# A change to a kernel

A Trainium2 kernel in raw Bass. Each change is traced through the code before it is run; then its result is given, and at the end why.

## The inputs

From the reference program:

~~~python
D_MODEL = 1024
BATCH = 1
SEQ = 1024
DEPTH = 2
GRID_W = 64
CTX_LEN = 256
N_EVEN = (DEPTH + 1) // 2
N_ODD = DEPTH // 2
N_MOD = 6
EPS = 1e-6
POOL_WINDOWS = (2, 4, 8, 16)
N_POOL = 4
POOL_GROUP = 3 * D_MODEL // 16
POOL_WIDTH = N_POOL * POOL_GROUP
FOURIER_WIDTH = D_MODEL // 4
AB_WIDTH = POOL_WIDTH + FOURIER_WIDTH
HEAD_DIM = 64
N_Q_HEADS = D_MODEL // 128
N_KV_HEADS = N_Q_HEADS // 4
GQA_GROUP = N_Q_HEADS // N_KV_HEADS
WINDOW = 128
BLOCK = 128
ROPE_THETA = 10000.0
RWKV_HEADS = D_MODEL // 128
RWKV_WIDTH = RWKV_HEADS * HEAD_DIM
DECAY_LORA = 64
AAA_LORA = 64
GATE_LORA = 128
GN_EPS = 64e-5
ATT_WIDTH = N_Q_HEADS * HEAD_DIM
KV_WIDTH = N_KV_HEADS * HEAD_DIM
CD_SIZES = (ATT_WIDTH, KV_WIDTH, KV_WIDTH, 3 * RWKV_WIDTH, DECAY_LORA, AAA_LORA, GATE_LORA)
CD_WIDTH = 2560
CD_OUT = ATT_WIDTH + RWKV_WIDTH
D_FF = 2816
kernel_name = 'hybrid_pool_fourier_swa_rwkv7_dit'
~~~

The reference program's inputs, by name, type and shape:

~~~text
x: float32 [1, 1024, 1024]
c: float32 [1, 1024]
ctx: float32 [1, 256, 1024]
c_ctx: float32 [1024]
ada_w: float32 [2, 1024, 6144]
ada_b: float32 [2, 6144]
norm1: float32 [2, 1024]
norm2: float32 [2, 1024]
ffn_up: float32 [2, 1024, 5632]
ffn_conv: float32 [2, 3, 5632]
ffn_down: float32 [2, 2816, 1024]
ab_w_in: float32 [1, 1024, 1024]
pool_w: float32 [1, 4, 192, 192]
pool_scale: float32 [1, 768]
fourier_w: float32 [1, 256, 256]
ab_w_out: float32 [1, 1024, 1024]
cd_w_in: float32 [1, 1024, 2560]
q_norm: float32 [1, 64]
k_norm: float32 [1, 64]
attn_sink: float32 [1, 8]
rwkv_conv: float32 [1, 3, 1536]
rwkv_w0: float32 [1, 2, 512]
rwkv_w2: float32 [1, 2, 64, 512]
rwkv_a0: float32 [1, 2, 512]
rwkv_a2: float32 [1, 2, 64, 512]
rwkv_k_k: float32 [1, 512]
rwkv_k_a: float32 [1, 512]
rwkv_r_k: float32 [1, 8, 64]
rwkv_lnx_w: float32 [1, 512]
rwkv_lnx_b: float32 [1, 512]
rwkv_g_up: float32 [1, 128, 512]
cd_w_out: float32 [1, 1024, 1024]
~~~

## The kernel

This version passes the check below. Parts that the changes do not touch are left out, as marked.

~~~python
import numpy as np
import concourse.bass as bass
from concourse import mybir
ALU = mybir.AluOpType
ACT = mybir.ActivationFunctionType
AX = mybir.AxisListType
F32 = mybir.dt.float32
F32R = mybir.dt.float32r
P = 128
D = 1024
KT = D // P
SEQ = 1024
CTX = 256
NT = SEQ + CTX
# ... lines 15 to 33 left out
class Kernel:
    def __init__(self, nc, a, out):
# ... lines 36 to 57 left out
        self.ones = place("ones", [P, P], F32)
        self.eye = place("eye", [P, P], F32)
        self.eye2 = place("eye2", [P, P // 2], F32)
        self.epsc = place("epsc", [P, 2], F32)
# ... lines 62 to 65 left out
        self.ps = nc.psum_tensor("ps", [P, 2, 4, 512], F32).__enter__()
    def place(self, name, shape, dt, at=None):
# ... lines 68 to 94 left out
        self.K, self.dram, self.nblk = K, dram, nblk
# ... lines 96 to 107 left out
    def divide_one(self, pool, raw, slot, nth, turn, to=None):
        K = self.K
# ... lines 110 to 116 left out
    mm = None
    w = slice(sub * P, (sub + 1) * P)
    for n, (wt, x) in enumerate([(K.whi, xhi), (K.whi, xlo), (K.wlo, xhi)]):
        for c, (at, width) in enumerate(cols):
# ... lines 121 to 123 left out
def bank_cols(K, slot, cols=COLS):
# ... lines 125 to 132 left out
        mm = pe.matmul(bank[32 * j:32 * j + 32, :], K.cond[:, k, :], piece[:, i * 512:(i + 1) * 512],
                       start=k == 0, stop=k == KT - 1)
# ... lines 135 to 137 left out
        mm = pe.transpose(bank[:, b * P:(b + 1) * P], row[:, b * P:(b + 1) * P], K.eye[:, :])
# ... lines 139 to 141 left out
    bias = K.S("ada_b")[:, layer * 48 + t:layer * 48 + t + 16]
# ... lines 143 to 146 left out
def gains_of(dve, K, n, conds=(0, 1)):
    part = 1 if n % 2 == 0 else 4
    g = K.S("norm").rearrange("p (n k) -> p n k", n=4)
    for c in conds:
        ins = dve.scalar_tensor_tensor(K.gs[:, n, :, c], K.mod[:, n // 2, part * KT:(part + 1) * KT, c],
                                       1.0, g[:, n, :], ALU.add, ALU.mult)
    return ins
class NormStream:
    CHUNKS = [(0, 512, 0), (512, 512, 0), (1024, 256, 1)]
# ... lines 156 to 158 left out
        self.K, self.n = K, n
        tag = f"ns{n}"
        self.acc = K.place(f"{tag}_acc", [P, NT], F32, at=at)
        self.sq = K.place(f"{tag}_sq", [P, 2, NT], F32, at=at + 5120)
# ... lines 163 to 180 left out
        K = self.K
        if m >= 3:
            act.wait_ge(self.acc_done, m - 2)
        to = self.acc[:, :] if m == 0 else self.sq[:, m % 2, :]
# ... lines 185 to 191 left out
        at, w, _ = self.CHUNKS[c]
# ... lines 193 to 200 left out
        at, w, _ = self.CHUNKS[c]
# ... lines 202 to 205 left out
        at, w, _ = self.CHUNKS[c]
# ... lines 207 to 210 left out
        at, w, _ = self.CHUNKS[c]
# ... lines 212 to 218 left out
        at, w, _ = self.CHUNKS[c]
# ... lines 220 to 230 left out
        at, w, _ = self.CHUNKS[c]
# ... lines 232 to 244 left out
        at, w, _ = self.CHUNKS[c]
# ... lines 246 to 250 left out
        at, w, _ = self.CHUNKS[c]
# ... lines 252 to 263 left out
        mm = pe.matmul(K.ps[:, slot, c, 0:width], wt[:, s, w], x[:, k, at:at + width],
                       start=start and n == 0, stop=stop and n == 2)
    return mm
class TokenNorm(NormStream):
    def __init__(self, K, n, n_chunks, added, t_at=None):
        self.K, self.n, self.added = K, n, added
# ... lines 270 to 273 left out
        self.sq = K.place(f"{tag}_sq", [P, 2, 512], F32, at=K.t_at + 2048)
# ... lines 275 to 281 left out
        at, w, _ = self.CHUNKS[c]
# ... lines 283 to 289 left out
        to = self.accs[c % 2][:, 0:w] if m == 0 else self.sq[:, m % 2, 0:w]
# ... lines 291 to 321 left out
    K.za = K.place("za", [P, 6, PW], F32, at=K.s_at)
    K.zb = K.place("zb", [P, 2, NT], F32, at=K.s_at + 4 * 6 * PW)
    za = K.za
    norm = NormStream(K, 0, K.s_at)
    row = K.place("ada_row0", [P, 512], F32, at=K.s_at + 28672)
    mats = K.place("dft_mats", [P, 3, 2, 256], F32, at=K.s_at + 24 * PW)
    win = K.place("pool_win", [P, 2, SEQ + 16], F32, at=K.ring_at)
    K.dft_g = K.place("dft_g", [P, 2, 512], F32, at=K.ring_at + 8320)
# ... lines 330 to 562 left out
    for c, (at, n) in enumerate(segs):
        ins = dve.scalar_tensor_tensor(K.h[:, m, at:at + n], bank_cols(K, slot)[:, at:at + n],
                                       K.part(layer, part, m, c), K.h[:, m, at:at + n], ALU.mult, ALU.add)
# ... lines 566 to 568 left out
        self.K, self.dram, self.layer, self.y_dram = K, dram, layer, y_dram
# ... lines 570 to 583 left out
        K = self.K
# ... lines 585 to 588 left out
        at = SEQ + (k % 2) * P
        return (K.uhi, K.ulo)[part][:, 4 * (m - 3 - self.n_side) + k // 2, at:at + P]
    def block(self, part, m):
        K = self.K
# ... lines 593 to 608 left out
        K = self.K
# ... lines 610 to 618 left out
        at, w, _ = self.chunks[c]
# ... lines 620 to 624 left out
        K = self.K
        at, w, _ = self.chunks[c]
# ... lines 627 to 630 left out
        K = self.K
        at, w, _ = self.chunks[c]
# ... lines 633 to 652 left out
        K, norm = self.K, self.norm
# ... lines 654 to 656 left out
        for c, (at, w, cond) in enumerate(self.chunks):
# ... lines 658 to 694 left out
    for at, n in segs:
# ... lines 696 to 705 left out
        self.K = K
# ... lines 707 to 740 left out
        K, W, norm = self.K, self.W, self.norm
        for c, (at, w) in enumerate(COLS[:2]):
# ... lines 743 to 765 left out
        K, norm, st, rc = self.K, self.norm, self.st, self.K.S("rconv")
# ... lines 767 to 812 left out
        K, norm, st, rc = self.K, self.norm, self.st, self.K.S("rconv")
# ... lines 814 to 827 left out
        self.K = K
# ... lines 829 to 841 left out
        at = 96 + (4 * e + r if r < 4 else 32 + 8 * e + 2 * (r - 4))
        col = self.K.mod.rearrange("p l t c -> p (l t c)")[:, bass.ds(at, 1)]
# ... lines 844 to 852 left out
        K = self.K
        bias = K.S("ada_b")[:, 48:96]
# ... lines 855 to 861 left out
def ffn_phase(K, tag, dram, layer, cols, segs, y_dram=None, out=None):
# ... lines 863 to 883 left out
        at = tap0 + t * 44 + (q % 2) * FT + q // 2 + 2 * g
# ... lines 885 to 1071 left out
            def activation(own, g, par, f):
                dve.wait_ge(conv_done, 4 * g + 2 * f + 2)
                dve.wait_ge(silu_done, 2 * g + f + 1)
                own.link(dve.tensor_tensor(cv[:, 1, 0:n_tok], cv[:, 1, 0:n_tok], cv[:, 0, 0:n_tok], ALU.mult))
                if not is_early(g) and f == 0:
                    dve.wait_ge(down_done, 8 * (g - 1))
                own.link(dve.tensor_copy(K.act_hi[:, par, f, 0:n_tok], cv[:, 1, 0:n_tok]))
                dve.tensor_tensor(K.act_lo[:, par, f, 0:n_tok], cv[:, 1, 0:n_tok],
                                  K.act_hi[:, par, f, 0:n_tok], ALU.subtract).then_inc(act_ready, 1)
# ... lines 1081 to 1124 left out
def pool_fourier_phase(K):
    nc, a = K.nc, K.a
    za, zb = K.za, K.zb
    HALF = SEQ // 2
# ... lines 1129 to 1264 left out
def attention_phase(K):
# ... lines 1266 to 1269 left out
    at = [K.u_at]
# ... lines 1271 to 1304 left out
    sq = K.place("att_sq", [P, NT + 2 * SEQ], F32, at=K.ring_at)
    rotq = K.place("att_rot_q", [P, P], F32, at=K.ring_at + 13312)
    eye = K.place("att_eye", [P, P], F32R, at=K.ring_at + 13824)
# ... lines 1308 to 1311 left out
    S = lambda n: K.sem("att_" + n)
    k_in, aux_in, tab_in, v_in, sink_in = [S(x) for x in ("k_in", "aux_in", "tab_in", "v_in", "sink_in")]
# ... lines 1314 to 1317 left out
        S(x) for x in ("factor", "normed", "turned", "cos", "sin", "roped")]
# ... lines 1319 to 1321 left out
        S(x) for x in ("scored", "maxed", "topped", "exp", "ds", "es", "den", "rden")]
    p_turned, p_act, p_dve, pv_done, rs_done, y_done = [
        S(x) for x in ("p_turned", "p_act", "p_dve", "pv", "rs", "y")]
    stored = [S("stored0"), S("stored1")]
    CHUNKS = [(2, 0, 512), (2, SEQ, CTX), (0, 0, 512), (1, 0, 512), (2, 512, 512), (0, 512, 512), (1, 512, 512)]
# ... lines 1327 to 1330 left out
    bank = lambda n: K.ps[:, n // 4, n % 4, :]
# ... lines 1332 to 1348 left out
    def chunk(c):
        x, col, w = CHUNKS[c % 7]
# ... lines 1351 to 1376 left out
    with nc.Block() as block:
        @block.sync
        def _(sp):
            def load_k(g):
                for half in range(2):
                    sp.dma_start(X[64 * half:64 * half + 64, 0:NT], K.z[4][64 * g:64 * g + 64, :]).then_inc(k_in, 16)
# ... lines 1383 to 1406 left out
        def _(pool):
            def cos_part(c):
                g, x, col, w = chunk(c)
# ... lines 1410 to 1419 left out
            def low_of(c, blocks):
                g, x, col, w = chunk(c)
# ... lines 1422 to 1461 left out
        def _(pe):
# ... lines 1463 to 1469 left out
            def factors(c):
                g, x, col, w = chunk(c)
# ... lines 1472 to 1477 left out
            def turn(c):
                g, x, col, w = chunk(c)
# ... lines 1480 to 1628 left out
        def _(act):
            def square(g, x):
                if x == 2:
                    act.wait_ge(k_in, 32 * (g + 1))
# ... lines 1633 to 1637 left out
                act.activation(sq[:, r], X[:, r], ACT.Square).then_inc(x_square, 1)
            def root(g, which, o):
                act.wait_ge(sums_done, 4 if g else which + 1)
                c0, c1 = ((0, 10), (10, 26))[which]
                act.activation(rms[:, g, c0:c1, :], o[:, 2 * c0:2 * c1].rearrange("p (t h) -> p t h", h=2), ACT.Sqrt,
                               bias=K.epsc[:, which:which + 1], scale=1.0 if which else 1.0 / 64).then_inc(root_done, 1)
            def high(c):
                g, x, col, w = chunk(c)
# ... lines 1646 to 1650 left out
                if x == 2:
                    act.copy(khi[:, g, col:col + w], X[:, r]).then_inc(k_hi, 1)
                    return
                if g == 1:
                    act.wait_ge(scored, 16 if col == 0 else 32)
                for hh in range(2):
                    q = slice(64 * hh, 64 * hh + 64)
                    act.copy(qs[q, 2 * x + hh, col:col + w], X[q, r]).then_inc(q_hi, 1)
# ... lines 1659 to 1663 left out
            def exponents(b, h):
# ... lines 1665 to 1669 left out
                act.activation(Pb[:, s, h, 0:W], s_ps(n)[:, 0:W], ACT.Exp, bias=ntop[:, s, h:h + 1],
                               scale=rms[:, g, 10 + 8 * (h // 2) + i, h % 2:h % 2 + 1],
# ... lines 1672 to 1734 left out
        def _(dve):
            def norm(c):
                g, x, col, w = chunk(c)
# ... lines 1738 to 1740 left out
            def rope(c):
                g, x, col, w = chunk(c)
# ... lines 1743 to 1752 left out
            def low_of(c):
                g, x, col, w = chunk(c)
# ... lines 1755 to 1810 left out
            dve.tensor_copy(eye[:, :], K.eye[:, :]).then_inc(consts, 1)
# ... lines 1812 to 1849 left out
CL = 64
# ... lines 1851 to 1853 left out
DECAY = float(np.exp(-0.5))
PAIRS = 4
TILES = PAIRS * TOK
RGROUPS = TILES // 2
LV = 5
NS = 3
GAP = 5
STAGES = 5 + 2 * LV
GN_EPS = 64e-5
class Rwkv:
    def __init__(self, K):
        self.K = K
        self.at, self.low = K.u_at, K.w_at
        keep, low = self.keep, self.low_keep
# ... lines 1868 to 1885 left out
        self.S = keep("S", [P, 2, 2, CL])
        self.k_in = keep("k_in", [P, 2, 256])
# ... lines 1888 to 1891 left out
        self.ta = keep("ta", [P, 2, 256])
        self.kk2 = keep("kk2", [P, 256])
# ... lines 1894 to 1896 left out
        self.kk = keep("kk", [P, 256])
        self.km = keep("km", [P, 2, 256])
        self.bp = keep("bp", [P, 256])
        self.one = keep("one", [P, 2, 256])
        self.yc = keep("yc", [P, 2, 256])
        self.sq = keep("sq", [P, 256])
# ... lines 1903 to 1905 left out
        self.mats = keep("mats", [P, PAIRS, 3, P])
        self.vec = keep("vec", [P, PAIRS, 10])
        self.der = keep("der", [P, PAIRS, 6])
        self.ss = keep("ss_k", [P, 4])
        self.sv = keep("ss_v", [P, 4])
# ... lines 1911 to 1917 stand in the diff
        self.at += -(-4 * int(np.prod(shape[1:])) // 32) * 32
        assert self.at <= self.K.s_end, (name, self.at - self.K.s_end)
        return t
# ... lines 1921 to 1925 left out
def rwkv_phase(K):
    nc, a = K.nc, K.a
    R = Rwkv(K)
# ... lines 1929 to 1938 left out
    (const_in, tail_in, eyes, one_set, halves, b1_ready, b1_read, b2_ready, b2_read, s_init, sg_done, kk2_done,
     c_done, cx_done, e_done, pend_done, x_done, km_done, inv_done, akk_done, scaled, sum_done, bp_done,
     be_done, squared, inv_v_done, shifted, moved, move_out, read, read_out, fin, y_early_in) = [K.sem("rw_" + n) for n in (
# ... lines 1942 to 1945 left out
    both = [(c, hp) for hp in range(2) for c in range(2)]
    HALF = [slice(0, 64), slice(64, 128)]
# ... lines 1948 to 1955 left out
    def latent_group(g):
        return group_cols(g) < SEQ
    def latents_upto(g):
        return sum(latent_group(x) for x in range(g + 1))
# ... lines 1960 to 1962 left out
    FIRST, DRAIN, LAST = -2 * GAP, 5 * TILES + 10, 5 * TILES + 33
# ... lines 1964 to 1969 left out
    def trail(k):
        if k >= 5 * TILES + 10:
            n = k - 5 * TILES - 6
            return (PAIRS - 1, n) if n < NC else None
        i, e = (k - 1) // GAP - TOK, (k - 1) % GAP
        return (i // TOK, 2 * (i % TOK) + e // 2) if i >= 0 and e in (0, 2) and i % TOK < (2 if i // TOK == PAIRS - 1 else TOK) else None
    def tail_slot(p, j):
        return 5 * TILES + 10 + 4 * j if p == PAIRS - 1 else 50 * (p + 1) + 10 * j + 9
# ... lines 1978 to 1991 stand in the diff
        g = k // 10 + 1
        return (g, k % 10) if 0 <= g < RGROUPS else (None, None)
    def b1_job(k):
        g, r = prep(k)
        if g is not None and (r == SPREAD or r == BONUS and latent_group(g)):
            return True
        return tail_at(k, 0) is not None or tail_at(k, 2) is not None
# ... lines 1999 to 2008 left out
    def side(j, h, d):
        return d ^ h if j % 2 else d
# ... lines 2011 to 2017 stand in the diff
    for k in range(FIRST, LAST):
        B1_USED[k] = sum(uses_b1(x) for x in range(FIRST, k))
        B2_USED[k] = sum(uses_b2(x) for x in range(FIRST, k))
    def start_slot(which, p):
        return (50 * p + 16, 0) if which == 0 else (50 * (p + 1) + 1, 1)
    def b1_after(k):
# ... lines 2024 to 2032 stand in the diff
        return b2_after(slot_of(g, SUMS))
    def bonus_read(g):
        return b1_after(slot_of(g, BONUS))
    def gate_read(g):
        while not latent_group(g):
            g -= 1
# ... lines 2039 to 2045 stand in the diff
        return b2_after(tail_step(n, 1))
    def scale_read(n):
        return b1_after(tail_step(n, 2))
    AGES = "NMO"
    BETA, KAPPA, VALUE, BR, KA, KR = 0, 4, 8, 10, 14, 18
    def at(kind, h, d):
# ... lines 2052 to 2059 stand in the diff
                                                    key=lambda x: start_slot(*x)))}
    def bank(s, b):
        return K.ps[:, s // 2, 2 * (s % 2) + b, :]
# ... lines 2063 to 2068 stand in the diff
        return m.rearrange("p (o d) c -> p o d c", o=1).to_broadcast([P, 2, 2, CL])
    def both_ways(x):
        return x.rearrange("p (o c) -> p o c", o=1).to_broadcast([P, 2, 256])
# ... lines 2072 to 2074 left out
    with nc.Block() as engines:
        @engines.sync
        def _(sp):
            sp.dma_start(R.mats[:, :, :, :], a["rw_mats"]).then_inc(const_in, 16)
            sp.dma_start(R.vec[:, :, :], a["rw_vec"]).then_inc(const_in, 16)
            def load(g):
                p, at, b = g // 5, group_cols(g), g % 2
                cols = slice(at, at + 256)
                sp.dma_start(R.k_in[:, b, :], K.z[10 + p][:, cols]).then_inc(kwa_in[b], 16)
# ... lines 2084 to 2098 left out
            for g in range(RGROUPS):
                if g + 2 < RGROUPS:
                    sp.wait_ge(be_done, g + 1)
                    sp.wait_ge(bp_done, latents_upto(g))
                    if g:
                        sp.wait_ge(b2_read, gate_read(g))
                    load(g + 2)
                if g + 3 < RGROUPS:
# ... lines 2107 to 2109 left out
                    if latent_group(g):
                        sp.wait_ge(b1_read, bonus_read(g))
                    load_v(g + 3)
                if g >= 7 and g - 7 < 20:
                    p, j = (g - 7) // 5, (g - 7) % 5 + 1
                    if j < 5:
                        sp.wait_ge(fin, tails_before(p, j) + 1)
# ... lines 2117 to 2131 left out
            for x in range(2):
                sp.wait_ge(stored[x], 16 * 2 * PAIRS)
            sp.wait_ge(y_early_in, 64)
        @engines.gpsimd
        def _(pool):
# ... lines 2137 to 2147 stand in the diff
            pool.tensor_scalar(R.der[:, :, 0:4], R.vec[:, :, 0:4], 0.5, 0.0, ALU.mult, ALU.add).then_inc(halves, 1)
            pool.tensor_scalar(R.der[:, :, 4:5], R.vec[:, :, 5:6], 0.5, 0.0, ALU.mult, ALU.add).then_inc(halves, 1)
            pool.tensor_scalar(R.der[:, :, 5:6], R.vec[:, :, 5:6], -0.5, 1.0, ALU.mult, ALU.add).then_inc(halves, 1)
            for k in range(FIRST, LAST):
                g, r = prep(k)
                if g is not None and r == SUMS:
                    pool.wait_ge(b2_read, sums_read(g))
                    pool.tensor_tensor(R.inv[:, :], R.ss[:, :], R.expo[:, :], ALU.pow).then_inc(inv_done, 1)
                t = tail_at(k, 1)
                if t is not None:
                    n = tails_before(*t)
                    pool.wait_ge(b2_read, var_read(n))
# ... lines 2160 to 2170 stand in the diff
                for q in SIDE:
                    mm = pe.matmul(B1[q, 256:512], K.ones[q, 0:64], x[q, :], start=True, stop=True)
                return mm
            def background(k):
# ... lines 2175 to 2182 stand in the diff
                        if n == 1:
                            pe.wait_ge(s_init, STARTS[which, p])
                        i = TOK * p + ORDER[p % 2].index(t)
                        pe.wait_ge(o_out[i % NS], i // NS + 1)
                        if n < NC - 1:
                            for q in SIDE:
                                mm = pe.matmul(B1[q, which * 64:which * 64 + 64], R.G[q, d, c, :], R.S[q, which, n % 2, :],
                                               start=True, stop=True)
                        if latent(t):
                            for q in SIDE:
                                mm = pe.matmul(B1[q, 128 + which * 64:192 + which * 64], R.S[q, which, n % 2, :],
# ... lines 2194 to 2200 stand in the diff
                    t = tail_at(k, 0)
                    if t is not None:
                        at = tail_cols(*t)
                        if k >= DRAIN:
                            pe.wait_ge(read_out, LAST_STEPS.index((1, 4 * t[1] + 3)) + 1)
                        mm = head_sums(R.Y[:, at:at + 256])
# ... lines 2207 to 2213 stand in the diff
                    pe.wait_ge(b1_read, B1_USED[DRAIN])
                    for i in range(TILES - NS, TILES):
                        pe.wait_ge(o_out[i % NS], i // NS + 1)
                        pe.wait_ge(y_out[i % NS], y_turns(i % NS, i // NS + 1))
                for which, n in last_steps(k):
                    d = direction(which, PAIRS - 1)
# ... lines 2220 to 2233 left out
                    mm.then_inc(read, 1)
            def rows(k):
# ... lines 2236 to 2262 stand in the diff
                        mm = pe.matmul(B2[:, 0:256], R.mats[:, g // 5, 2, :], R.gl[:, g % 2, :], start=True, stop=True)
                    mm.then_inc(b2_ready, 1)
            def tile_step(k, age):
                i, n = tile_at(k, age)
                s, turn, t = i % NS, i // NS, token_tile(i)
                g, tl = i // 2, t % 2
                b0, b1 = bank(s, 0), bank(s, 1)
                ar = R.ar[:, g % 3, tl]
# ... lines 2271 to 2289 left out
                elif n == 1:
                    pe.wait_ge(tm_out[s], turn + 1)
                    for kind, src in enumerate((R.beta, R.kappa)):
                        for d in range(2):
                            halves_of = ar[:, d, :, :].rearrange("p m (c x) -> p (m c) x", c=2)
                            for c, hp in both:
                                to = bank(s, hp)[HALF[c], kind * 256:(kind + 1) * 256].rearrange("p (m d x) -> p d m x", m=2, d=2)
# ... lines 2297 to 2327 left out
                elif n < 3 + 2 * LV:
# ... lines 2329 to 2333 left out
                    for h, d in HD:
                        for c in range(2):
                            q, x, px = operands(h, d, c)
                            to = c ^ d if j == LV - 1 else c
                            mm = pe.matmul(bank(s, q)[HALF[to], P + h * CL:P + (h + 1) * CL], x, px,
                                           start=True, stop=True)
                    if j < LV - 1:
                        for c in range(2):
                            for h, d in HD:
                                q, x, px = operands(h, d, c)
                                to = side(j + 1, h, d)
# ... lines 2345 to 2361 left out
                else:
                    pe.wait_ge(w_out[s], turn + 1)
                    for d in range(2):
                        for c, hp in both:
                            gq = bank(s, c)[HALF[hp], d * P:(d + 1) * P]
                            to, x = (gq, BR + 1) if latent(t) else (gq[:, 0:CL], 1)
                            to = to.rearrange("p (k c) -> p k c", c=CL)
# ... lines 2369 to 2400 left out
        def _(act):
            def squares(k):
                g, r = prep(k)
                if g is not None and r == 0:
# ... lines 2405 to 2410 left out
                        act.wait_ge(cx_done, g)
                        act.wait_ge(be_done, g)
# ... lines 2413 to 2418 stand in the diff
                    act.wait_ge(halves, 3)
# ... lines 2420 to 2445 stand in the diff
                    p = g // 5
                    if g:
                        act.wait_ge(scaled, 3 * g)
                        act.wait_ge(bp_done, latents_upto(g - 1))
                    act.activation(R.km[:, :, :], R.ta[:, :, :], ACT.Identity, bias=R.der[:, p, 5:6],
                                   scale=R.der[:, p, 4:5]).then_inc(x_done, 1)
            def decays(k):
                g, r = prep(k)
                if g is not None and r == 4:
# ... lines 2455 to 2457 left out
                    act.activation(R.cx[:, :, :], R.cx[:, :, :], ACT.Exp, scale=-DECAY).then_inc(e_done, 1)
                    act.activation(R.e1[:, :, :], R.c[:, :, :], ACT.Exp, scale=-DECAY).then_inc(e_done, 1)
                    act.activation(R.pend[:, p % 2, 0, at:at + 4], R.c[:, 0, CL - 1::CL], ACT.Exp, scale=-DECAY)
                    act.activation(R.pend[:, p % 2, 1, at:at + 4], R.c[:, 1, 0::CL], ACT.Exp,
                                   scale=-DECAY).then_inc(pend_done, 1)
                    act.wait_ge(pend_done, g + 1)
                    act.activation(R.c[:, :, :], R.c[:, :, :], ACT.Exp, scale=DECAY).then_inc(e_done, 1)
            def gates(k):
                g, r = prep(k)
                if g is not None and r == GATE and latent_group(g):
                    at = group_cols(g)
                    act.wait_ge(b2_ready, b2_after(k))
                    p = g // 5
                    if p >= 2:
                        act.wait_ge(fin, tails_before(p - 2, 4) + 1)
                    act.copy(R.gate[:, p % 2, at:at + 256], B2[:, 0:256]).then_inc(b2_read, 1)
            def centred(k):
                t = tail_at(k, 0)
                if t is not None:
                    n = tails_before(*t)
                    act.wait_ge(b1_read, centre_read(n))
                    act.activation(R.sq[:, :], R.yc[:, n % 2, :], ACT.Square).then_inc(squared, 1)
            def tile_step(k, age):
# ... lines 2481 to 2493 left out
                elif 3 < n < 3 + 2 * LV and n % 2 == 0:
# ... lines 2495 to 2501 left out
                    if n == ZSTEP:
                        for q in range(2):
                            z = banks(s)[HALF[q], ::-1 if q else 1, 384:512]
                            ins = act.copy(AZ[HALF[q], s, :, 64:128].rearrange("p (h d) c -> p d h c", d=2),
                                           z.rearrange("p d (h c) -> p d h c", h=2))
                        ins.then_inc(z_out[s], 1)
# ... lines 2508 to 2510 left out
                elif n == 4 + 2 * LV and latent(t):
                    act.wait_ge(o_out[s], turn + 1)
                    p = i // TOK
                    if p:
                        j = i % TOK // 2
                        if j:
                            act.wait_ge(b1_read, centre_read(tails_before(p - 1, j)))
                    act.copy(R.Y[:, t * P:(t + 1) * P].rearrange("p (c x) -> p c x", c=2),
                             banks(s)[:, :, 384:448]).then_inc(y_out[s], 1)
            for k in range(FIRST, DRAIN):
                for what in ACT_ORDER[k % 10]:
                    if what in AGES:
                        if tile_at(k, AGES.index(what)) is not None:
                            tile_step(k, AGES.index(what))
                    elif what == "q":
# ... lines 2526 to 2533 stand in the diff
                        decays(k)
                    elif what == "g":
                        gates(k)
# ... lines 2537 to 2543 stand in the diff
            eye = K.eye2[:, :].rearrange("p (o c) -> p o c", o=1).to_broadcast([P, NS * 4, CL])
            for x in (M, XT0):
                ins = dve.tensor_copy(x[:, :, :, :].rearrange("p s u c -> p (s u) c"), eye)
            ins.then_inc(eyes, 1)
            def background(k):
                g, r = prep(k)
                for which, x in ((0, follow(k)), (1, trail(k))):
                    if x is not None and x[1] == 0:
# ... lines 2552 to 2554 left out
                        dve.wait_ge(b1_read, B1_USED[k])
# ... lines 2556 to 2558 left out
                dve.wait_ge(b1_read, B1_USED[k])
                dve.wait_ge(b1_ready, B1_USED[k] + 1)
                for which, p, n in scans(k):
# ... lines 2562 to 2564 left out
                    if n < NC - 1:
                        dve.wait_ge(o_out[i % NS], i // NS + 1)
                        ins = dve.scalar_tensor_tensor(R.S[:, which, (n + 1) % 2, :], B1[:, which * 64:which * 64 + 64],
                                                 R.pend[:, p % 2, d, c:c + 1], R.HP[:, d, c, :], ALU.mult, ALU.add)
                for which, p, n in scans(k):
                    d = direction(which, p)
                    c, t = chunk(n, d), ORDER[d][n // 2]
                    i = TOK * p + ORDER[p % 2].index(t)
                    if latent(t):
                        dve.wait_ge(y_out[i % NS], y_turns(i % NS, i // NS + 1))
# ... lines 2575 to 2583 stand in the diff
                    ins = dve.tensor_tensor(R.bonus[:, g // 5 % 2, at:at + 256], b, R.v[:, g % 3, :], ALU.mult)
                t = tail_at(k, 0)
                if t is not None:
                    at = tail_cols(*t)
                    n = tails_before(*t)
# ... lines 2589 to 2592 left out
                    ins = dve.scalar_tensor_tensor(R.yc[:, n % 2, :], b, -1.0 / 64, R.Y[:, at:at + 256], ALU.mult, ALU.add)
                t = tail_at(k, 2)
                if t is not None:
# ... lines 2596 to 2602 stand in the diff
                    d = direction(which, PAIRS - 1)
                    c = chunk(n, d)
                    x = LAST_STEPS.index((which, n))
                    if n < NC - 1:
                        at = LAST_MOVES.index((which, n))
                        dve.wait_ge(moved, at + 1)
                        dve.scalar_tensor_tensor(R.S[:, which, (n + 1) % 2, :], bank(2 - 2 * which, n % 2)[:, 0:64],
                                                 R.pend[:, (PAIRS - 1) % 2, d, c:c + 1], R.HP[:, d, c, :], ALU.mult,
# ... lines 2611 to 2616 left out
            def finish(k):
# ... lines 2618 to 2623 left out
                dve.wait_ge(b1_read, scale_read(n))
# ... lines 2625 to 2627 left out
                dve.wait_ge(b2_read, gate_read(5 * p + t[1]))
                dve.tensor_tensor(z, z, R.gate[:, p % 2, at:at + 256], ALU.mult).then_inc(fin, 1)
            def prepare(k):
                g, r = prep(k)
                if g is None:
                    return
# ... lines 2634 to 2640 stand in the diff
                    way = slice(None, None, -1 if d else 1)
                    dve.tensor_tensor_scan(R.c[:, d, way], R.one[:, d, way], R.sg[:, d, way], 0.0, ALU.mult,
                                           ALU.add).then_inc(c_done, 1)
                if r == 3:
# ... lines 2645 to 2647 left out
                    dve.tensor_tensor(R.km[:, :, :], R.km[:, :, :], both_ways(R.k_in[:, b, :]), ALU.mult).then_inc(km_done, 1)
                if r == 4:
                    dve.wait_ge(b1_read, spread_read(g))
# ... lines 2651 to 2654 left out
                if r == 5:
# ... lines 2656 to 2662 left out
                    for d in range(2):
                        ins = dve.tensor_tensor(chunks(R.ar[:, g % 3, :, d, 0, :])[:, :, ::-1 if d else 1, :],
                                                pairs_of(R.cx[:, d, :]), pairs_of(R.kk[:, :]), ALU.mult)
                    ins.then_inc(scaled, 1)
# ... lines 2667 to 2683 left out
            def tile_step(k, age):
# ... lines 2685 to 2687 left out
                if n == 1:
                    dve.wait_ge(pairs[s], turn + 1)
                    dve.wait_ge(tail_in, 32)
                    dve.tensor_tensor(TS[:, s, BR:BR + 12, :].rearrange("p (q h) c -> p h q c", h=2),
                                      banks(s)[:, :, 128:512].rearrange("p h (q c) -> p h q c", c=CL),
                                      R.mask[:, :, :, :].rearrange("p (o k) d c -> p o (k d) c", o=1)
                                      .to_broadcast([P, 2, 6, CL]), ALU.mult).then_inc(masked[s], 1)
# ... lines 2695 to 2701 left out
                elif 3 <= n < 3 + 2 * LV and n % 2 == 1:
                    j = (n - 3) // 2
                    dve.wait_ge(p_done[s], LV * turn + j + 1)
                    dve.tensor_tensor(PX[:, s].rearrange("p (b h) c -> p b h c", b=2),
                                      banks(s)[:, :, 0:128].rearrange("p b (h c) -> p b h c", h=2),
                                      R.level[:, 2 + 2 * j:4 + 2 * j, :].rearrange("p (o h) c -> p o h c", o=1)
                                      .to_broadcast([P, 2, 2, CL]), ALU.mult).then_inc(p_out[s], 1)
                elif n == 4 + 2 * LV:
# ... lines 2710 to 2717 left out
                    ins = dve.tensor_tensor(R.HP[:, :, c0:c0 + 2, :], hp,
                                            R.pend[:, p % 2, :, c0:c0 + 2].rearrange("p d (c o) -> p d c o", o=1)
                                            .to_broadcast([P, 2, 2, 64]), ALU.mult)
                    if latent(t):
                        ins = dve.tensor_tensor(
# ... lines 2723 to 2725 left out
                    ins.then_inc(o_out[s], 1)
# ... lines 2727 to 2752 left out
    K = Kernel(nc, a, out)
    K.z = nc.dram_tensor("z_scratch", (ZT, P, NT), F32, kind="Internal").ap()
    K.y = nc.dram_tensor("y_scratch", (KT, P, SEQ), F32, kind="Internal").ap()
# ... lines 2756 to 2790 left out
    two = lambda v: np.concatenate([v, v])[:, None]
# ... lines 2792 to 2837 left out
def _constants(arr, f):
    half = 32
    inv = (np.float32(10000.0) ** (-np.arange(0, half, 2, dtype=np.float32) / half)).astype(np.float32)
# ... lines 2841 to 2859 left out
    for way in range(2):
        before = src < dst if way == 0 else src > dst
# ... lines 2862 to 2874 left out
    col = lambda v: v.reshape(4, P)
# ... lines 2876 to 2880 left out
    lora = [np.concatenate([f["rwkv_w2"][0, way], f["rwkv_a2"][0, way]]) for way in range(2)]
# ... lines 2882 to 2894 left out
~~~

## The check

Each version is built for the chip and then run in the instruction-level simulator with its race detector on. The run must end, and the outputs must be finite and agree with the reference within bounds. A version can fail by a data race, a semaphore race, a deadlock, NaN or inf, wrong values, a read of memory that it has not written, or a refusal by the build. The simulator fills memory that was never written with NaN and refuses most reads of bytes that still belong to an earlier tile.

## Change 1, to the kernel above

~~~diff
--- before.py
+++ after.py
@@ -1911,7 +1911,6 @@
         self.inv = keep("inv_k", [P, 4])
         self.inv_v = keep("inv_v", [P, 4])
         self.expo = keep("expo", [P, 4])
-        self.heads = keep("heads", [P, 2])
         self.geps = keep("geps", [P, 2])
     def keep(self, name, shape):
         t = self.K.place("rw_" + name, shape, F32, at=self.at)
@@ -1978,14 +1977,14 @@
     def tail_at(k, of):
         for p in range(PAIRS):
             for j in range(1, 5):
-                if tail_slot(p, j) + [0, 2, (6, 5)[p == PAIRS - 1]][of] == k:
+                if tail_slot(p, j) + ([0, 2, 5] if p == PAIRS - 1 else [0, 3, 6])[of] == k:
                     return p, j
         return None
     def tail_cols(p, j):
         return (j - 1 if p % 2 else 4 - j) * 256
     def tails_before(p, j):
         return 4 * p + j - 1
-    LORA, SUMS, SPREAD, GATE, BONUS = (0, 2), 1, 4, 6, 8
+    LORA, SUMS, SPREAD, GATE, BONUS = (0, 2), 2, 4, 6, 8
     def slot_of(g, r):
         return 10 * g - 10 + r
     def prep(k):
@@ -2011,7 +2010,13 @@
     ZSTEP = 8
     def uses_b2(k):
         g, r = prep(k)
-        return g is not None and (r in LORA or r == SUMS or r == GATE and latent_group(g)) or tail_at(k, 1) is not None
+        return g is not None and (r in LORA or r == GATE and latent_group(g)) or tail_at(k, 1) is not None
+    def uses_both(k):
+        g, r = prep(k)
+        return g is not None and r in LORA or tail_at(k, 1) is not None
+    def spreads(k):
+        g, r = prep(k)
+        return g is not None and r == SPREAD or tail_at(k, 2) is not None
     def direction(which, p):
         return p % 2 if which == 0 else 1 - p % 2
     B1_USED, B2_USED = {}, {}
@@ -2024,9 +2029,10 @@
         return B1_USED[k] + 1
     def b2_after(k):
         return B2_USED[k] + uses_b2(k)
-    def lora_before(k):
-        slots = [slot_of(g, r) for g in range(RGROUPS) for r in LORA]
-        return max([x for x in slots if x < k], default=None)
+    def both_before(k):
+        return max([x for x in range(FIRST, k) if uses_both(x)], default=None)
+    def spread_before(k):
+        return max([x for x in range(FIRST, k) if spreads(x)], default=None)
     def spread_read(g):
         return b1_after(slot_of(g, SPREAD))
     def sums_read(g):
@@ -2039,7 +2045,7 @@
         return b2_after(slot_of(g, GATE))
     def tail_step(n, of):
         k = tail_slot(n // 4, n % 4 + 1)
-        return k + [0, 2, (6, 5)[n // 4 == PAIRS - 1]][of]
+        return k + ([0, 2, 5] if n // 4 == PAIRS - 1 else [0, 3, 6])[of]
     def centre_read(n):
         return b1_after(tail_step(n, 0))
     def var_read(n):
@@ -2052,8 +2058,8 @@
         return kind + 2 * d + h
     PE_ORDER = ["rMbON", "rbONM", "OrbMN", "OrMbN", "ObrMN",
                 "bNOMr", "rNOMb", "OMbNr", "OrbMN", "bOrNM"]
-    ACT_ORDER = ["qcglkOMNsd", "OkNqcsgldM", "sqNOdMlcgk", "qsgOkdMNlc", "qdlgsckOMN",
-                "cMNlgOkqds", "kscldMNOqg", "dsNlkqgOMc", "gksOcNMlqd", "cgkdsNMqOl"]
+    ACT_ORDER = ["qcglkOMNd", "OkNqcgldM", "qNOdMlcgk", "qgOkdMNlc", "qdlgckOMN",
+                "cMNlgOkqd", "kcldMNOqg", "dNlkqgOMc", "gkOcNMlqd", "cgkdNMqOl"]
     DVE_ORDER = ["NbOpMf", "bONfpM", "fObMpN", "pOfbNM", "ObNfMp",
                 "NbpOMf", "MpONbf", "OMNfbp", "bMONpf", "NbpOMf"]
     STARTS = {x: n + 1 for n, x in enumerate(sorted([(w, p) for w in range(2) for p in range(PAIRS)],
@@ -2063,6 +2069,7 @@
     def banks(s):
         return K.ps[:, s // 2, 2 * (s % 2):2 * (s % 2) + 2, :]
     B1, B2 = K.ps[:, 1, 2, :], K.ps[:, 1, 3, :]
+    B12 = K.ps[:, 1, 2:4, :]
     def units(ap):
         return ap.rearrange("p (h d) c -> p h d c", h=2)
     def over_heads(m):
@@ -2137,11 +2144,7 @@
             pool.memset(R.one[:, :, :], 1.0).then_inc(one_set, 1)
             pool.memset(R.expo[:, :], -0.5).then_inc(one_set, 1)
             pool.memset(R.geps[:, 0:1], GN_EPS).then_inc(one_set, 1)
-            pool.memset(R.heads[:, :], 0.0).then_inc(one_set, 1)
-            pool.wait_ge(one_set, 4)
-            pool.memset(R.heads[0:64, 0:1], 1.0).then_inc(one_set, 1)
-            pool.memset(R.heads[64:128, 1:2], 1.0).then_inc(one_set, 1)
-            pool.wait_ge(one_set, 6)
+            pool.wait_ge(one_set, 3)
             pool.memset(R.one[:, 0, 0::CL], 0.0).then_inc(one_set, 1)
             pool.memset(R.one[:, 1, CL - 1::CL], 0.0).then_inc(one_set, 1)
             pool.wait_ge(const_in, 32)
@@ -2160,11 +2163,19 @@
                     pool.tensor_tensor(R.inv_v[:, :], R.sv[:, :], R.expo[:, :], ALU.pow).then_inc(inv_v_done, 1)
         @engines.tensor
         def _(pe):
-            def spread(inv):
-                for tl in range(2):
-                    for h in range(2):
-                        mm = pe.matmul(B1[HALF[h], 256 + tl * P:256 + (tl + 1) * P],
-                                       inv[:, 2 * tl + h:2 * tl + h + 1].to_broadcast([P, 64]), K.eye[:, :],
+            def spread(k, inv):
+                pe.wait_ge(b2_read, B2_USED[k])
+                for c in range(2):
+                    for tl, h in both:
+                        mm = pe.matmul(B12[HALF[h], tl, 256 + c * CL:256 + (c + 1) * CL],
+                                       inv[HALF[tl], 2 * c + h:2 * c + h + 1].to_broadcast([CL, CL]), K.eye2[HALF[tl], :],
+                                       start=True, stop=True)
+                return mm
+            def token_sums(x, col):
+                for c in range(2):
+                    for tl, h in both:
+                        mm = pe.matmul(B12[HALF[tl], h, col + c:col + c + 1],
+                                       x[HALF[h], tl * P + c * CL:tl * P + (c + 1) * CL], K.ones[HALF[h], 0:1],
                                        start=True, stop=True)
                 return mm
             def head_sums(x):
@@ -2175,8 +2186,8 @@
                 g, r = prep(k)
                 if uses_b1(k):
                     pe.wait_ge(b1_read, B1_USED[k])
-                    if lora_before(k) is not None:
-                        pe.wait_ge(b2_read, b2_after(lora_before(k)))
+                    if both_before(k) is not None:
+                        pe.wait_ge(b2_read, b2_after(both_before(k)))
                     for which, p, n in scans(k):
                         d = direction(which, p)
                         c, t = chunk(n, d), ORDER[d][n // 2]
@@ -2194,7 +2205,7 @@
                                                R.Q[q, d, c * CL:(c + 1) * CL], start=True, stop=True)
                     if g is not None and r == SPREAD:
                         pe.wait_ge(inv_done, g + 1)
-                        mm = spread(R.inv)
+                        mm = spread(k, R.inv)
                     if g is not None and r == BONUS and latent_group(g):
                         pe.wait_ge(bp_done, latents_upto(g))
                         mm = head_sums(R.bp)
@@ -2207,7 +2218,7 @@
                     t = tail_at(k, 2)
                     if t is not None:
                         pe.wait_ge(inv_v_done, tails_before(*t) + 1)
-                        mm = spread(R.inv_v)
+                        mm = spread(k, R.inv_v)
                     mm.then_inc(b1_ready, 1)
             def last_scans(k):
                 if k == DRAIN:
@@ -2236,27 +2247,25 @@
                 g, r = prep(k)
                 if uses_b2(k):
                     pe.wait_ge(b2_read, B2_USED[k])
+                    if uses_both(k):
+                        pe.wait_ge(b1_read, B1_USED[k])
+                    elif spread_before(k) is not None:
+                        pe.wait_ge(b1_read, b1_after(spread_before(k)))
                     if g is not None and r in LORA:
                         way = LORA.index(r)
                         pe.wait_ge(kwa_in[g % 2], 32 * (g // 2 + 1))
                         pe.wait_ge(const_in, 32)
-                        pe.wait_ge(b1_read, B1_USED[k])
                         for part, side in ((0, 0), (1, 1), (0, 1), (1, 0)):
-                            to = (B2[:, 0:256], B1[:, 256:512])[part]
+                            to = (B2, B1)[part][:, 0:256]
                             mm = pe.matmul(to[SIDE[side], :], R.mats[SIDE[part], g // 5, way, 64 * side:64 * side + 64],
                                            R.wal[SIDE[part], g % 2, :], start=True, stop=True)
                     if g is not None and r == SUMS:
                         pe.wait_ge(kk2_done, g + 1)
-                        pe.wait_ge(one_set, 8)
-                        for tl in range(2):
-                            mm = pe.matmul(B2[:, 2 * tl:2 * tl + 2], R.kk2[:, tl * P:(tl + 1) * P], R.heads[:, :],
-                                           start=True, stop=True)
+                        mm = token_sums(R.kk2, 256)
                     t = tail_at(k, 1)
                     if t is not None:
                         pe.wait_ge(squared, tails_before(*t) + 1)
-                        for tl in range(2):
-                            mm = pe.matmul(B2[:, 8 + 2 * tl:10 + 2 * tl], R.sq[:, tl * P:(tl + 1) * P], R.heads[:, :],
-                                           start=True, stop=True)
+                        mm = token_sums(R.sq, 260)
                     if g is not None and r == GATE and latent_group(g):
                         n = sum(1 for x in range(g % 2, g + 1, 2) if latent_group(x))
                         pe.wait_ge(gl_in[g % 2], 16 * n)
@@ -2413,6 +2422,8 @@
                     act.activation(R.kk2[:, :], R.k_in[:, g % 2, :], ACT.Square, scale=R.vec[:, p, 4:5]).then_inc(kk2_done, 1)
             def lora(k):
                 g, r = prep(k)
+                if uses_both(k):
+                    act.wait_ge(b2_ready, b2_after(k))
                 if g is not None and r in LORA:
                     p = g // 5
                     way = LORA.index(r)
@@ -2420,26 +2431,25 @@
                     if g:
                         act.wait_ge(cx_done, g)
                         act.wait_ge(be_done, g)
-                    act.wait_ge(b2_ready, b2_after(k))
                     act.activation(R.sg[:, way, :], B2[:, 0:256], ACT.Tanh, bias=R.der[:, p, way:way + 1], scale=0.5)
-                    act.activation(R.ta[:, way, :], B1[:, 256:512], ACT.Tanh, bias=R.der[:, p, 2 + way:3 + way],
-                                   scale=0.5).then_inc(b2_read, 1)
+                    ins = act.activation(R.ta[:, way, :], B1[:, 0:256], ACT.Tanh, bias=R.der[:, p, 2 + way:3 + way],
+                                         scale=0.5)
+                t = tail_at(k, 1)
+                if t is not None:
+                    n = tails_before(*t)
+                    act.wait_ge(one_set, 5)
+                    if n:
+                        act.wait_ge(inv_v_done, n)
+                    ins = act.activation(R.sv[:, :].rearrange("p (c h) -> p h c", h=2), B12[:, :, 260:262], ACT.Identity,
+                                         bias=R.geps[:, 0:1], scale=1.0 / 64)
+                if g is not None and r == SUMS:
+                    ins = act.activation(R.ss[:, :].rearrange("p (c h) -> p h c", h=2), B12[:, :, 256:258], ACT.Identity,
+                                         bias=K.epsc[:, 0:1])
+                if uses_both(k):
+                    ins.then_inc(b2_read, 1)
+                if g is not None and r in LORA:
                     act.wait_ge(b2_read, b2_after(k))
                     act.activation(R.sg[:, way, :], R.sg[:, way, :], ACT.Copy, bias=0.5, scale=0.5).then_inc(sg_done, 1)
-            def sums(k):
-                g, r = prep(k)
-                t = tail_at(k, 1)
-                if g is not None and r == SUMS or t is not None:
-                    act.wait_ge(b2_ready, b2_after(k))
-                    if t is not None:
-                        n = tails_before(*t)
-                        act.wait_ge(one_set, 8)
-                        if n:
-                            act.wait_ge(inv_v_done, n)
-                        ins = act.activation(R.sv[:, :], B2[:, 8:12], ACT.Identity, bias=R.geps[:, 0:1], scale=1.0 / 64)
-                    if g is not None and r == SUMS:
-                        ins = act.activation(R.ss[:, :], B2[:, 0:4], ACT.Identity, bias=K.epsc[:, 0:1])
-                    ins.then_inc(b2_read, 1)
             def keys(k):
                 g, r = prep(k)
                 if g is not None and r == LORA[1]:
@@ -2526,8 +2536,6 @@
                         squares(k)
                     elif what == "l":
                         lora(k)
-                    elif what == "s":
-                        sums(k)
                     elif what == "k":
                         keys(k)
                     elif what == "d":
@@ -2537,7 +2545,7 @@
                     else:
                         centred(k)
             for k in range(DRAIN, LAST):
-                sums(k)
+                lora(k)
                 centred(k)
         @engines.vector
         def _(dve):
@@ -2575,9 +2583,11 @@
                         y = R.Y[:, c * CL:(c + 1) * CL]
                         ins = dve.tensor_tensor(y, y, B1[:, 128 + which * 64:192 + which * 64], ALU.add)
                 b = B1[:, 256:512]
+                by_tile = B12[:, :, 256:384]
+                tiles_of = lambda x: x.rearrange("p (t x) -> p t x", t=2)
                 if g is not None and r == SPREAD:
-                    ins = dve.scalar_tensor_tensor(R.kk[:, :], R.k_in[:, g % 2, :], R.vec[:, g // 5, 4:5], b, ALU.mult,
-                                                   ALU.mult)
+                    ins = dve.scalar_tensor_tensor(tiles_of(R.kk[:, :]), tiles_of(R.k_in[:, g % 2, :]),
+                                                   R.vec[:, g // 5, 4:5], by_tile, ALU.mult, ALU.mult)
                 if g is not None and r == BONUS and latent_group(g):
                     at = group_cols(g)
                     dve.wait_ge(v_in[g % 3], 16 * (g // 3 + 1))
@@ -2596,7 +2606,8 @@
                     p, n = t[0], tails_before(*t)
                     if n >= 2:
                         dve.wait_ge(stored[n % 2], 16 * (n // 2))
-                    ins = dve.scalar_tensor_tensor(R.z[:, n % 2, :], R.yc[:, n % 2, :], R.vec[:, p, 7:8], b, ALU.mult, ALU.mult)
+                    ins = dve.scalar_tensor_tensor(tiles_of(R.z[:, n % 2, :]), tiles_of(R.yc[:, n % 2, :]),
+                                                   R.vec[:, p, 7:8], by_tile, ALU.mult, ALU.mult)
                 ins.then_inc(b1_read, 1)
             def last_scans(k):
                 for which, n in last_steps(k):
@@ -2634,7 +2645,7 @@
                 b, p = g % 2, g // 5
                 if r in (2, 3):
                     d = r - 2
-                    dve.wait_ge(one_set, 8)
+                    dve.wait_ge(one_set, 5)
                     dve.wait_ge(sg_done, 2 * g + d + 1)
                     if g:
                         dve.wait_ge(be_done, g)
~~~

### Trace

**Step 1. Hunks in order.**
- `R.heads` is removed, along with its place in the arena.
- `tail_at` / `tail_step`: the middle tail offset for p<3 goes 2→3; p=3 keeps [0,2,5]. SUMS goes 1→2.
- `uses_b2` drops SUMS. `uses_both`, `spreads`, `both_before` and `spread_before` are new.
- `ACT_ORDER` loses "s".
- `B12` covers banks (1,2) and (1,3).
- Pool: `one_set` now totals 5, waited on at 3.
- PE: `spread` is split over both banks with K=64; `token_sums` is new. `background` waits on `both_before`.
- PE `rows`: new `b1_read` waits, LORA goes to B1[:,0:256], sums to columns 256..257 and 260..261.
- ACT: `sums` is merged into `lora`.
- DVE: spread readers use `by_tile`; the `one_set` wait becomes 5.

**Step 2. Removed `heads` and the counts.** `one`, `expo` and `geps` give 3, then the two strided memsets give 5. The Pool waits for 3; DVE and ACT wait for 5, which is reachable. Printed code reads `R.heads` nowhere. The PE wait for 8 guarded `heads`; `token_sums` reads `K.ones`, which the printed `head_sums` already reads in this phase.

**Step 3. Do the slots still separate B1 and B2?** Fifty slots per pair with GAP 5 give TOK=10, TILES=40, DRAIN=210, LAST=233. Residues mod 10: LORA 0 and 2, SUMS 2, SPREAD 4, GATE 6, BONUS 8. Tails for p=0 are 69, 72, 75, so residues 9, 2, 5. `trail` needs (k-1)%5 in (0,2), so residues 1, 3, 6, 8. `follow` is left out; its start 50p+16 has residue 6. On the printed slots no B1 job falls on residue 0 or 2. Last pair: tail sums 214, 218, 222, 226; middle 216, 220, 224, 228; spreads 219, 223, 227, 231. None coincide. p=2's last tail is 199, 202, 205.

**Step 4. Can `ins` be unbound, or SUMS go uncounted?** SUMS has r=2, and 2 is in LORA, so `uses_both` holds and `b2_ready` rises once. ACT waits for `b2_after(k)` and makes one `b2_read` increment. At k=216 only the tail branch runs, and it sets `ins`.

**Step 5. Cross-engine order on both banks.** At k=4 `spread` waits `b2_read >= B2_USED[4]`, covering ACT's reads of slot 2. Its own job had already waited `b1_read >= B1_USED[4]`. GATE at 6 waits `b1_after(spread_before(6))`, which covers DVE's read of B2[:,256:384] from slot 4 or 5. LORA at 10 waits for `B2_USED` and `B1_USED`, so gate and bonus are consumed. At 14, `background` waits for slot 12's ACT reads. In the drain, 218 waits for 216, 219 for both, and 220 for 219. These close engine against engine.

**Step 6. Deadlock?** Rows at 72 need `kk2_done` (ACT slot 70), `squared` (ACT `centred(69)`) and B1 reads through 71. ACT's order at residue 2 is "qNOdMlcgk"; the centred square it needs dates from slot 69. Spread at 74 needs Pool's `inv_done`, which needs `b2_read` of slot 72. In the drain `lora(216)` follows `centred(214)`. No cycle appears in the printed waits.

**Step 7. Values.** `token_sums` puts tokens tl·128+c·64+m of head h on partition 64·tl+m, bank h, column col+c. ACT's "p (c h) -> p h c" stores it at column 2c+h. `spread` reads `inv[HALF[tl], 2c+h]` against `eye2[HALF[tl]]` and writes partitions of head h, bank tl, columns 256+64c. `by_tile` takes 256:384 of each bank, so token tl·128+64c+n lands correctly. `eye2` is [128,64] and is copied elsewhere as a 64-wide identity for both halves. Shapes [64,64]×[64,64] and [64,64]×[64,1] agree.

**Step 8. Buffer reuse.** ACT rewrites `R.sq` at 79 after waiting for PE's completion of 72. `R.sv` has the `inv_v_done` wait. For `R.ss`, Pool's old read leads through `inv_done`, PE's spread and `b2_ready` back to ACT. `R.inv_v` for item n is written after rows of its slot, behind the previous spread in PE's in-order completion. These hold.

**Step 9. Do two row tiles meet in one PSUM bank?** The Trainium skill's PSUM page states that two TensorE writes from different row tiles of one tiling mode into one bank × quadrant collide unless software orders them. Within `token_sums`, h selects both row tile and bank: row 0→B1, row 1→B2. Within `spread`, tl does the same. Within LORA, `to = (B2, B1)[part]` gives row tile 0→B2, row tile 1→B1: the opposite pairing. `SIDE` is defined on left-out lines; `mats` is stacked w2 then a2, and part 0 feeds the decay `sg`, so `SIDE[0]` reads as partitions 0:64.

**Step 10. Residue 2, group 0 (k=-8).** The last LORA matmul is (part 1, side 0): row tile 1, writing B1[0:64, 0:256], N=256. Next comes `pe.wait_ge(kk2_done, 1)`, which concerns ACT's square from slot -10 and does not wait for PE. Then `token_sums(R.kk2, 256)` starts with tl=0, h=0: row tile 0, writing B1[0:64, 256:257]. Same bank, same quadrants 0 and 1, different row tiles, no semaphore on the LORA matmul between them. Only queue order stands there. The tensor engine page says matmuls of different row groups run concurrently, with starts about 4 ns apart, though completing in order. Distinct columns do not help, since the rule is by bank × quadrant.

**Step 11. Is the old code free of this adjacency?** The old LORA slot held nothing after it; sums sat in slot 1, used K=128, and waited on `b2_read`. Old `head_sums` and the scans pair row half q with partition half q, so between them no quadrant sees two row tiles. The merge into slot 2 creates the conflict, and it recurs for every group.

**Step 12. Weighing.** Counts, values and engine-to-engine waits close. The open access is B1[0:64] in slot 2, written by row tile 1 and then row tile 0 unordered, on every schedule from the first group on. The forecast is a PSUM bank conflict reported as a race. The doubt is whether the detector treats two TensorE writes as ordered by their queue; if so, the version would pass.

Verdict before the run: it fails with a data race (chance of passing: 42 in 100).

### Result

The version failed with a data race.

~~~text
PsumBankConflict: PSUM bank conflict (core 0): PE WRITE(ps) and the earlier PE WRITE(ps) both use PSUM bank 6, partitions 0-31, and nothing orders them: the earlier instruction is PE instruction #8538 and engine PE is only synchronized with PE instructions through #8534. PSUM collision: two Tensor Engine matmuls from different row tiles (stationary operands at SBUF partitions 64 and 0, tiling mode 64x64) write the same PSUM bank quadrant (partitions 0-63 and 0-63) without ordering. The PE array runs different row tiles of one tiling mode concurrently; on trn2 this is NRT error 1004 (PSUM_COLLISION) at 4 or more fp32 columns per matmul and silently wrong sums at 1-2 columns.
Prior Instruction I-11629 :  PE Matmult out=[dt.float32@ps_set+3072:[[4096, 64], [1, 256]]] in=[dt.float32@rw_wal_11258_set+32768:[[512, 64], [1, 256]], dt.float32@rw_mats_11275_set+98432:[[1536, 64], [1, 64]]] start_tensor_calc=True stop_tensor_calc=True tile_size=(64, 64) tile_position=(64, 0) 
Current Instruction I-11631 :  PE Matmult wait:S[rw_kk2_done]>=1 out=[dt.float32@ps_set+3328:[[4096, 64], [1, 1]]] in=[dt.float32@ones_60_set:[[128, 64], [1, 1]], dt.float32@rw_kk2_11262_set:[[256, 64], [1, 64]]] start_tensor_calc=True stop_tensor_calc=True tile_size=(64, 64) tile_position=(0, 0) 
~~~

## Trying a fix

Step 10: I-11629 is the LORA matmul at row tile 64, I-11631 the first `token_sums(R.kk2, 256)` matmul at row tile 0, both in bank 6, `B1`. The repair must match step 9's opposite pairings; swapping LORA's banks and ACT's two reads does so without a wait.

~~~diff
--- before.py
+++ after.py
@@ -2257,5 +2257,5 @@
                         pe.wait_ge(const_in, 32)
                         for part, side in ((0, 0), (1, 1), (0, 1), (1, 0)):
-                            to = (B2, B1)[part][:, 0:256]
+                            to = (B1, B2)[part][:, 0:256]
                             mm = pe.matmul(to[SIDE[side], :], R.mats[SIDE[part], g // 5, way, 64 * side:64 * side + 64],
                                            R.wal[SIDE[part], g % 2, :], start=True, stop=True)
@@ -2432,6 +2432,6 @@
                         act.wait_ge(cx_done, g)
                         act.wait_ge(be_done, g)
-                    act.activation(R.sg[:, way, :], B2[:, 0:256], ACT.Tanh, bias=R.der[:, p, way:way + 1], scale=0.5)
-                    ins = act.activation(R.ta[:, way, :], B1[:, 0:256], ACT.Tanh, bias=R.der[:, p, 2 + way:3 + way],
+                    act.activation(R.sg[:, way, :], B1[:, 0:256], ACT.Tanh, bias=R.der[:, p, way:way + 1], scale=0.5)
+                    ins = act.activation(R.ta[:, way, :], B2[:, 0:256], ACT.Tanh, bias=R.der[:, p, 2 + way:3 + way],
                                          scale=0.5)
                 t = tail_at(k, 1)
~~~

In slot 2, row tile 0 now writes only `B1` and row tile 1 only `B2`, for LORA and both `token_sums` calls. Columns, counts and waits stay as they were, and each activation follows its own matrix. Every LORA slot already waits for the earlier readers of both banks. The remaining risk is a second fault in `spread` or the drain that the early stop hid; the printed waits there close, so a pass is likely. Chance of passing: 82 in 100.

The patched version passed the check.

The pass confirms that putting LORA's parts on the banks of `token_sums` cures the fault: row tiles 0 and 1 no longer share a bank in slot 2. The run was not on a chip. No wait is added and nothing of the change is given up. "The repair must match step 9's opposite pairings" is too strong: ordering the sums behind LORA by a semaphore could also serve. The pairings could also be matched by swapping the two banks in `token_sums` and in ACT's reads of the sums. The semaphore was not run.

## Why change 1 failed

The rule that decides the case stands in the Trainium skill's PSUM page: TensorE writes from different row tiles of one tiling mode into one bank × quadrant need software to order them, and disjoint columns are no defence. Queue order is not enough. Before the change, the sums came in slot 1, used K=128 and waited on `b2_read` for ACT's reads of slot 0's LORA output. By that page a chip can raise error 1004 or give silently wrong sums; the failing version was not run on one.

The trace in hindsight. The forecast of the trace was right, and step 10 decided it. Step 9's map of `SIDE` to partitions was a guess over left-out lines; the LORA matmul's tile position (64, 0) confirms it.

Step 3 is false in "no B1 job falls on residue 0 or 2": its own list has a tail sum at 222. This is harmless to the LORA slots, since LORA ends before 190.

Step 12's "The open access is B1[0:64]" is too narrow. LORA part 1, side 1 and h=0, tl=1 share B1[64:128], and LORA part 0 and h=1 share B2. These pairs are likely conflicts that the message does not name; the patched version separates them too. Step 12's doubt over queue order is settled: the checker does not accept it across row tiles of one tiling mode.

To carry over. When matmuls with K of 64 or less are moved next to each other on the tensor queue, list for each the row tile of its stationary operand and its PSUM bank and quadrants. Writes from two row tiles of one tiling mode into one bank × quadrant need a semaphore wait or an explicit drain between them, even at disjoint columns; otherwise put them in different banks or different quadrants.
